# A change to a kernel

A Trainium2 kernel in Tile. Each change is traced through the code before it is run; then its result is given, and at the end why.

## The inputs

From the reference program:

~~~python
D_MODEL = 1024
BATCH = 1
SEQ = 512
DEPTH = 1
HEAD_DIM = 64
ATTN_HEADS = 8
DILATION_GROUPS = ((128, 1), (512, 4), (2048, 16))
N_GROUPS = len(DILATION_GROUPS)
ATTN_WIDTH = ATTN_HEADS * HEAD_DIM
QKV_WIDTH = N_GROUPS * ATTN_WIDTH
BLOCK = 128
ROPE_THETA = 10000.0
NEG_INF = -1e30
SSM_GROUP = 16
SSM_GROUPS = 32
SSM_WIDTH = SSM_GROUP * SSM_GROUPS
SSM_STATE = 64
DT_MIN = 1e-3
DT_MAX = 1e-1
N_BRANCH = 2
IN_WIDTH = 3 * QKV_WIDTH + SSM_WIDTH + N_BRANCH * D_MODEL
D_FF = -(-(8 * D_MODEL) // (3 * 256)) * 256
DN_ALPHA = (2.0 * DEPTH) ** 0.25
DN_BETA = (8.0 * DEPTH) ** -0.25
LN_EPS = 1e-5
kernel_name = "dilated_attn_s5_gated_hybrid_deepnorm"
~~~

The reference program's inputs, by name, type and shape:

~~~text
x: float32 [1, 512, 1024]
w_in: float32 [1, 1024, 7168]
b_gate: float32 [1, 2, 1024]
w_attn_br: float32 [1, 512, 1024]
w_ssm_br: float32 [1, 512, 1024]
w_out: float32 [1, 1024, 1024]
ssm_a_re: float32 [1, 32, 64]
ssm_a_im: float32 [1, 32, 64]
ssm_log_dt: float32 [1, 32]
ssm_b_re: float32 [1, 32, 64, 16]
ssm_b_im: float32 [1, 32, 64, 16]
ssm_c_re: float32 [1, 32, 16, 64]
ssm_c_im: float32 [1, 32, 16, 64]
ssm_d: float32 [1, 512]
w_glu: float32 [1, 512, 1024]
ln1_g: float32 [1, 1024]
ln1_b: float32 [1, 1024]
w_ff_gate: float32 [1, 1024, 2816]
w_ff_up: float32 [1, 1024, 2816]
w_ff_down: float32 [1, 2816, 1024]
ln2_g: float32 [1, 1024]
ln2_b: float32 [1, 1024]
~~~

## The kernel

This version passes the check below. Parts that the changes do not touch are left out, as marked.

~~~python
import math
from collections import deque
from contextlib import ExitStack
import numpy as np
import concourse.bass as bass
import concourse.tile as tile
from concourse import mybir
F32 = mybir.dt.float32
F32R = mybir.dt.float32r
I32 = mybir.dt.int32
AF = mybir.ActivationFunctionType
ALU = mybir.AluOpType
P = 128
S = 512
D = 1024
KT = D // P
NTT = S // P
DFF = 2816
NFF = DFF // P
NH = 8
NPAIR = 4
NG = 32
NGP = 16
ALPHA = 2.0 ** 0.25
EPS = 1e-5
RND = 12582912.0
NEG = -1e30
STEPS = [("u", 0, un, c) for un in range(2) for c in range(2)]
# ... lines 29 to 33 left out
N_GLU = len(STEPS)
N_BR = N_GLU + 4
N_OUT = N_BR + 8
N_FF = N_OUT + 8
N_DOWN = N_FF + 2 * NFF
NLAST = 4
A0, A1 = 17, 35
class Later:
    def __init__(self, eng):
        self.eng, self.ops = eng, deque()
    def __getattr__(self, name):
        fn = getattr(self.eng, name)
        return lambda *a, **k: self.ops.append((fn, a, k))
    def take(self, n):
        while n > 0 and self.ops:
            fn, a, k = self.ops.popleft()
            fn(*a, **k)
            n -= 1
    def take_from(self, other, n):
        for _ in range(n):
            self.ops.append(other.ops.popleft())
    def interleave(self, *others):
        sizes = [len(o.ops) for o in others]
        while any(o.ops for o in others):
            o = max(((len(o.ops) / max(s, 1), -j) for j, (o, s) in enumerate(zip(others, sizes))))
            self.ops.append(others[-o[1]].ops.popleft())
class Weights:
    def __init__(self, nc, pool, split):
        self.nc, self.split_to = nc, split
        self.units, self.raw, self.views = [], {}, {}
        self.free = deque((pool, n) for n in range(3))
        self.held = deque()
        self.pool = pool
        self.n_dma = self.n_split = 0
    def add(self, src, k, slot=None):
        self.units.append((src, k, slot))
    def load(self):
        m = self.n_dma
        if m == len(self.units):
            return
        self.n_dma += 1
        self.raw[m] = self.pool.tile([P, 2048], F32, tag="wraw", name=f"raw{m}", bufs=2)
        self.nc.sync.dma_start(self.raw[m], self.units[m][0])
    def take_slot(self, n):
        pool, j = self.free.popleft()
        self.held.append((pool, j))
        hi = pool.tile([P, 1024], F32R, tag=f"whi{j}", name=f"whi{j}_{n}", bufs=1)
        lo = pool.tile([P, 1024], F32R, tag=f"wlo{j}", name=f"wlo{j}_{n}", bufs=1)
        return hi, lo
    def put(self, n, hi, lo):
        k = self.units[n // 2][1]
        self.views[n] = tuple(z.rearrange("p (k c) -> p k c", k=k) for z in (hi, lo))
    def split(self):
        n = self.n_split
        if n == 2 * len(self.units):
            return
        self.n_split += 1
        m, u = divmod(n, 2)
        slot = self.units[m][2]
        if slot is None:
            hi, lo = self.take_slot(n)
        else:
            z = slot(f"w{n}", F32R)
            hi, lo = z[:, 0:1024], z[:, 1024:2048]
        self.split_to(hi, lo, self.raw[m][:, 1024 * u : 1024 * (u + 1)])
        self.put(n, hi, lo)
        if u == 1:
            del self.raw[m]
            self.load()
    def release(self):
        self.free.append(self.held.popleft())
        self.split()
def emit(ctx, tc, i, out):
    nc = tc.nc
    pe, dve, act, pool, sp = nc.tensor, nc.vector, nc.scalar, nc.gpsimd, nc.sync
    cp = ctx.enter_context(tc.tile_pool(name="cp", bufs=1))
    wp = ctx.enter_context(tc.tile_pool(name="wp", bufs=1))
    ap_ = ctx.enter_context(tc.tile_pool(name="ap_", bufs=4))
    ps = ctx.enter_context(tc.tile_pool(name="ps", bufs=1, space=bass.MemoryType.PSUM))
    dr = ctx.enter_context(tc.tile_pool(name="dr", bufs=1, space=bass.MemoryType.DRAM))
    def bank(n, name):
        return ps.tile([P, 512], F32, tag=f"b{n}", name=name)
    def ring(*ns):
        state = [0]
        def nxt(name):
            state[0] += 1
            return bank(ns[(state[0] - 1) % len(ns)], name)
        return nxt
    dense, scores, turned, outs = ring(0, 1, 2), ring(3, 4), ring(5, 6), ring(7)
    def split(hi, lo, src, scale=None):
        if scale is None:
            act.copy(hi, src)
            dve.tensor_tensor(lo, src, hi.bitcast(F32), op=ALU.subtract)
        else:
            act.mul(hi, src, scale)
            dve.scalar_tensor_tensor(lo, src, scale, hi.bitcast(F32), op0=ALU.mult, op1=ALU.subtract)
    def mm3(dst, a, b, first, last):
        pe.matmul(dst, a[0], b[0], start=first, stop=False)
        pe.matmul(dst, a[0], b[1], start=False, stop=False)
        pe.matmul(dst, a[1], b[0], start=False, stop=last)
    def act_pair(name):
        hi = [ap_.tile([P, 4, 512], F32R, tag="act", name=f"{name}_hi{j}") for j in range(2)]
        lo = [ap_.tile([P, 4, 512], F32R, tag="act", name=f"{name}_lo{j}") for j in range(2)]
        return hi, lo
    def kslice(pair, k, cols=slice(None)):
        return pair[0][k // 4][:, k % 4, cols], pair[1][k // 4][:, k % 4, cols]
    pa_ctx = ExitStack()
    pa = pa_ctx.enter_context(tc.tile_pool(name="pa", bufs=1))
    at = pa_ctx.enter_context(tc.tile_pool(name="at", bufs=2))
    def big(n, name, dt=F32):
        return pa.tile([P, 2048], dt, tag=f"big{n}", name=name)
    def gat(n, name, dt=F32):
        return pa.tile([P, 2048], dt, tag=f"gat{n}", name=name)
    w = Weights(nc, wp, split)
    w.add(None, 8)
    for n in range(2, N_GLU, 2):
        kind, g, un, _ = STEPS[n]
        if kind == "u":
# ... lines 152 to 155 left out
            w.add(i["w_in"][2 + 6 * g + 2 * "kqv".index(kind) + un], 4 if kind == "v" else 8)
    for un in range(2):
        w.add(i["w_glu"][un], 4)
    for un in range(4):
        w.add(i["w_br"][un], 4)
    for un in range(2):
        w.add(i["w_out"][un], 2)
    for un in range(2, 4):
        w.add(i["w_out"][un], 2, lambda name, dt: ffslot(name, dt))
    for f in range(NFF):
        w.add(i["w_gu"][f], 8)
    for f in range(NFF // 2):
        w.add(i["w_dn"][f], 1)
    warm = at.tile([P, 512], F32, tag="tv", name="warm")
    pool.memset(warm, 0.0)
    wb_ = dense("warm_b")
    wact = at.tile([P, 1], F32, tag="wact", name="wact", bufs=1)
    act.activation(wact, warm[:, 0:1], AF.Exp)
    for _ in range(4):
        pe.matmul(wb_, warm[:, 0:P], warm, start=True, stop=True)
    ident = cp.tile([P, P], F32, name="ident")
    xr = [big(4 + j, f"x_raw{j}") for j in range(2)]
    xp = act_pair("x")
    small = pa.tile([P, 3, NGP], F32, name="small")
    wu0 = big(0, "wu0_raw").rearrange("p (e k c) -> p e k c", e=2, k=8)
    wu0_src = i["w_in"][0].rearrange("p (e k c) -> p e k c", e=2, k=8)
    sp.dma_start(xr[0][:, 0:1024], i["xT"][:, 0:1024])
    act.dma_start(wu0[:, :, 0:4], wu0_src[:, :, 0:4])
    sp.dma_start(small, i["ssm_small"])
    sp.dma_start(xr[0][:, 1024:2048], i["xT"][:, 1024:2048])
    act.dma_start(wu0[:, :, 4:8], wu0_src[:, :, 4:8])
    sp.dma_start(xr[1][:, 0:1024], i["xT"][:, 2048:3072])
    sp.dma_start(xr[1][:, 1024:2048], i["xT"][:, 3072:4096])
    w.n_dma = 1
    w.n_split = 2
    w.load()
    rope = pa.tile([P, 2, 512], F32, name="rope")
    masks = pa.tile([P, 2, 256], F32, name="masks")
    bgate = pa.tile([P, 16], F32, name="bgate")
# ... lines 195 to 197 left out
    dmat = pa.tile([P, 8, 16], F32, name="dmat")
    sp.dma_start(sm, i["ssm_bc"])
    w.load()
    sp.dma_start(dmat, i["dmat"])
    sp.dma_start(bgate, i["bgate"])
    sp.dma_start(ident, i["ident"])
    sp.dma_start(rope, i["rope"])
    sp.dma_start(masks, i["masks"])
    late = Later(dve)
    t16s = big(8, "t16s").rearrange("p (n g) -> p n g", g=NGP)
    n16 = iter(range(128))
    def t16():
        return t16s[:, next(n16), :]
    def ts(o, a, s1, op0, s2=None, op1=None, eng=dve):
        if s2 is None:
            eng.tensor_scalar(o, a, s1, None, op0=op0)
        else:
            eng.tensor_scalar(o, a, s1, s2, op0=op0, op1=op1)
    def stt(o, a, s1, b, op0, op1, eng=dve):
        eng.scalar_tensor_tensor(o, a, s1, b, op0=op0, op1=op1)
    def tt(o, a, b, op, eng=dve):
        eng.tensor_tensor(o, a, b, op=op)
    def nearest(o, a, scale, eng):
        ts(o, a, scale, ALU.mult, eng=eng)
        ts(o, o, RND, ALU.add, eng=eng)
        ts(o, o, RND, ALU.subtract, eng=eng)
    def exp16(o, a, eng):
        w0, w1, w2, w3, w4, w5 = (t16() for _ in range(6))
        wi = t16().bitcast(I32)
        wj = t16().bitcast(I32)
        ts(w0, a, -160.0, ALU.max, 140.0, ALU.min, eng=eng)
        nearest(w1, w0, 1.4426950408889634, eng)
        stt(w2, w1, -0.693359375, w0, ALU.mult, ALU.add, eng=eng)
        ts(w4, w1, 0.5, ALU.mult, eng=eng)
        stt(w2, w1, 2.12194440e-4, w2, ALU.mult, ALU.add, eng=eng)
        ts(w4, w4, RND, ALU.add, eng=eng)
        ts(w3, w2, 1.9875691500e-4, ALU.mult, eng=eng)
        ts(w4, w4, RND, ALU.subtract, eng=eng)
        stt(w3, w3, 1.3981999507e-3, w2, ALU.add, ALU.mult, eng=eng)
        tt(w5, w1, w4, ALU.subtract, eng=eng)
        stt(w3, w3, 8.3334519073e-3, w2, ALU.add, ALU.mult, eng=eng)
        ts(wi, w4, 127.0, ALU.add, 8388608.0, ALU.mult, eng=eng)
        stt(w3, w3, 4.1665795894e-2, w2, ALU.add, ALU.mult, eng=eng)
        ts(wj, w5, 127.0, ALU.add, 8388608.0, ALU.mult, eng=eng)
        stt(w3, w3, 1.6666665459e-1, w2, ALU.add, ALU.mult, eng=eng)
        stt(w3, w3, 5.0000001201e-1, w2, ALU.add, ALU.mult, eng=eng)
        tt(w3, w3, w2, ALU.mult, eng=eng)
        stt(w3, w3, 1.0, w2, ALU.add, ALU.add, eng=eng)
        tt(w3, w3, wi.bitcast(F32), ALU.mult, eng=eng)
        tt(o, w3, wj.bitcast(F32), ALU.mult, eng=eng)
    def sincos16(a, parts):
        n, y, y2, s, c, q0, q1, q2, p0, p1 = (t16() for _ in range(10))
        r0, r1 = Later(dve), Later(dve)
        nearest(n, a, 0.6366197723675814, r0)
        stt(y, n, -1.5703125, a, ALU.mult, ALU.add, eng=r0)
# ... lines 253 to 255 left out
        tt(y2, y, y, ALU.mult, eng=r0)
        ts(s, y2, -1.9515295891e-4, ALU.mult, eng=r0)
        ts(c, y2, 2.443315711809948e-5, ALU.mult, eng=r0)
        stt(s, s, 8.3321608736e-3, y2, ALU.add, ALU.mult, eng=r0)
        stt(c, c, -1.388731625493765e-3, y2, ALU.add, ALU.mult, eng=r0)
        stt(s, s, -1.6666654611e-1, y2, ALU.add, ALU.mult, eng=r0)
        stt(c, c, 4.166664568298827e-2, y2, ALU.add, ALU.mult, eng=r0)
        tt(s, s, y, ALU.mult, eng=r0)
        stt(c, c, -0.5, y2, ALU.add, ALU.mult, eng=r0)
        tt(s, s, y, ALU.add, eng=r0)
        ts(c, c, 1.0, ALU.add, eng=r0)
        for _ in range(3):
            r1.ops.append(r0.ops.popleft())
        ts(q1, n, -0.5, ALU.add, eng=r1)
        nearest(q1, q1, 0.5, r1)
        stt(q2, q1, -2.0, n, ALU.mult, ALU.add, eng=r1)
        ts(q0, q1, -0.5, ALU.add, eng=r1)
        nearest(q0, q0, 0.5, r1)
        stt(q1, q0, -2.0, q1, ALU.mult, ALU.add, eng=r1)
        ts(q0, q2, -1.0, ALU.mult, 1.0, ALU.add, eng=r1)
        ts(q1, q1, -2.0, ALU.mult, 1.0, ALU.add, eng=r1)
        late.take_from(r1, 3)
        late.interleave(r0, r1, *parts)
        so, co = t16(), t16()
        tt(so, q0, s, ALU.mult, eng=late)
        tt(co, q0, c, ALU.mult, eng=late)
        tt(p0, q2, c, ALU.mult, eng=late)
        tt(p1, q2, s, ALU.mult, eng=late)
        tt(so, so, p0, ALU.add, eng=late)
        tt(co, co, p1, ALU.subtract, eng=late)
        tt(so, so, q1, ALU.mult, eng=late)
        tt(co, co, q1, ALU.mult, eng=late)
        return so, co
    def cmul(eng, dst_r, dst_i, ar, ai, br, bi, t0, t1):
        eng.tensor_tensor(dst_r, ar, br, op=ALU.mult)
        eng.tensor_tensor(t0, ai, bi, op=ALU.mult)
        eng.tensor_tensor(dst_i, ar, bi, op=ALU.mult)
        eng.tensor_tensor(t1, ai, br, op=ALU.mult)
        eng.tensor_tensor(dst_r, dst_r, t0, op=ALU.subtract)
        eng.tensor_tensor(dst_i, dst_i, t1, op=ALU.add)
    def bc(a, n):
        return a.unsqueeze(2).broadcast_to([P, NGP, n])
    ptmp = pa.tile([P, 2, NGP, 4], F32, name="ptmp")
    def powers(t, eng):
        for n0 in (1, 2, 4):
            lim = min(t.shape[3], 2 * n0 + 1)
            s, m = slice(n0 + 1, lim), lim - n0 - 1
            cmul(eng, t[:, 0, :, s], t[:, 1, :, s], t[:, 0, :, 1 : m + 1], t[:, 1, :, 1 : m + 1],
                 bc(t[:, 0, :, n0], m), bc(t[:, 1, :, n0], m), ptmp[:, 0, :, :m], ptmp[:, 1, :, :m])
    are, aim, ldt = (small[:, j, :] for j in range(3))
    dtt, er, cr, ci, den, w0, w1, w2, w3, w4 = (t16() for _ in range(10))
    pw = pa.tile([P, 2, NGP, 9], F32, name="pw")
    a8 = pa.tile([P, 2, NGP, 8], F32, name="a8")
    a64 = pa.tile([P, 2, NGP], F32, name="a64")
    neg = pa.tile([P, 2, NGP], F32, name="neg")
    pwn = pa.tile([P, NGP, 8], F32, name="pwn")
    a8n, a64n = neg[:, 0], neg[:, 1]
    ar1, ai1 = pw[:, 0, :, 1], pw[:, 1, :, 1]
    la, lb = Later(dve), Later(dve)
    exp16(dtt, ldt, la)
    tt(den, are, are, ALU.mult, eng=lb)
    tt(w0, aim, aim, ALU.mult, eng=lb)
    for z in (pw, a8):
        lb.memset(z[:, 0, :, 0], 1.0)
        lb.memset(z[:, 1, :, 0], 0.0)
    tt(den, den, w0, ALU.add, eng=lb)
    ts(bgate, bgate, 0.5, ALU.mult, eng=lb)
    lb.reciprocal(den, den)
    late.interleave(la, lb)
    tt(er, are, dtt, ALU.mult, eng=late)
    tt(dtt, aim, dtt, ALU.mult, eng=late)
    exp16(er, er, la)
    so, co = sincos16(dtt, [la])
    tt(ar1, er, co, ALU.mult, eng=late)
    tt(ai1, er, so, ALU.mult, eng=late)
    ts(w1, ar1, -1.0, ALU.add, eng=la)
    tt(w2, ai1, aim, ALU.mult, eng=la)
    tt(ci, ai1, are, ALU.mult, eng=la)
    tt(cr, w1, are, ALU.mult, eng=la)
    tt(w3, w1, aim, ALU.mult, eng=la)
    tt(cr, cr, w2, ALU.add, eng=la)
    tt(ci, ci, w3, ALU.subtract, eng=la)
    tt(cr, cr, den, ALU.mult, eng=la)
    tt(ci, ci, den, ALU.mult, eng=la)
    powers(pw, lb)
    bb = pa.tile([P, 2, NGP, 16], F32, name="bb")
    btmp = [zt[:, 256 * j : 256 * (j + 1)].rearrange("p (g h) -> p g h", g=NGP) for j in range(2)]
    b_raw = sm[:, 0].rearrange("p r (g h) -> p r g h", h=16)
    c_raw = sm[:, 1].rearrange("p r (g h) -> p r g h", h=16)
    cmul(la, bb[:, 0], bb[:, 1], bc(cr, 16), bc(ci, 16), b_raw[:, 0], b_raw[:, 1], *btmp)
    late.interleave(la, lb)
    ts(pwn, pw[:, 1, :, 0:8], -1.0, ALU.mult, eng=late)
    n_powers = len(late.ops)
    def step_powers():
        late.tensor_copy(a8[:, :, :, 1], pw[:, :, :, 8])
        powers(a8, late)
        cmul(late, a64[:, 0], a64[:, 1], a8[:, 0, :, 7], a8[:, 1, :, 7], a8[:, 0, :, 1], a8[:, 1, :, 1],
             ptmp[:, 0, :, 0], ptmp[:, 1, :, 0])
        ts(a8n, a8[:, 1, :, 1], -1.0, ALU.mult, eng=late)
        ts(a64n, a64[:, 1], -1.0, ALU.mult, eng=late)
    w.put(0, *w.take_slot(0))
    w.put(1, *w.take_slot(1))
    for q in range(4):
        for k in (2 * q, 2 * q + 1):
            split(xp[0][k // 4][:, k % 4, :], xp[1][k // 4][:, k % 4, :], xr[k // 4][:, 512 * (k % 4) : 512 * (k % 4) + 512])
            if q < 2:
                e, ks = k % 2, slice(4 * q, 4 * q + 4)
                split(w.views[e][0][:, ks], w.views[e][1][:, ks], wu0[:, e, ks])
            late.take(3)
    zds = [at.tile([P, 512], F32, tag="tv", name=f"zd{j}") for j in range(2)]
    def outer(eng, dst, a, b, bn, gh):
        nq = 1 if eng is pool else 2
        n = 8 // nq
        for q in range(nq):
# ... lines 370 to 372 left out
            z = (zt if nq == 1 else zds[q]).rearrange("p (g j h) -> p g j h", g=n, j=8)
            ar, ai = (a[:, r, gs].unsqueeze(2).broadcast_to(sh) for r in range(2))
            br, bi = (b[:, r, gs, 0:8].unsqueeze(3).broadcast_to(sh) for r in range(2))
            dre, dim = dst[:, ds, 0], dst[:, ds, 1]
            eng.tensor_tensor(dre, ar, br, op=ALU.mult)
            eng.tensor_tensor(z, ai, bi, op=ALU.mult)
            eng.tensor_tensor(dre, dre, z, op=ALU.subtract)
            if bn is not None:
                bm = bn[:, gs, 0:8].unsqueeze(3).broadcast_to(sh)
                eng.tensor_tensor(dim, ar, bm, op=ALU.mult)
            else:
# ... lines 384 to 386 left out
    def by_group(t):
        return t.rearrange("p (g r j h) -> p g r j h", g=8, r=2, j=8)
# ... lines 389 to 393 left out
    def pool_half():
        outer(pool, zss[0], bb, pw[:, :, :, 1:9], None, 0)
        outer(pool, cat[0], c_raw, pw, pwn, 0)
    def turn_b():
        for r in range(2):
            for par in range(2):
                sp.dma_start(bb2[64 * r : 64 * r + 64, par], bb[64 * par : 64 * par + 64, r])
    def turn_c(gh):
        ca[gh] = gat(1 + gh, f"cas{gh}").rearrange("p (a g e) -> p a g e", a=2, g=8)
        tf = cat[gh].rearrange("p g r j h -> p r g (j h)")
        for r in range(2):
            for par in range(2):
                sp.dma_start(ca[gh][64 * r : 64 * r + 64, par], tf[64 * par : 64 * par + 64, r])
    def make_pm(gh):
        pmT[gh] = big((0, 7)[gh], f"pmT{gh}").rearrange("p (g r m) -> p g r m", g=8, r=2)
        zf = zss[gh].rearrange("p g r j h -> p (g r) (j h)")
        pf = pmT[gh].rearrange("p g r m -> p (g r m)")
        for q in range(4):
            b = scores(f"pt{gh}{q}")
            for e in range(4):
                pe.transpose(b[:, 128 * e : 128 * e + 128], zf[:, 4 * q + e, :], ident)
            act.copy(pf[:, 512 * q : 512 * (q + 1)], b)
    kdr = dr.tile([NG, 16, 240], F32, name="kdr")
    tm = [None, None]
    def make_k():
        zer = pa.tile([16, 1, 112], F32, name="zer")
        pool.memset(zer, 0.0)
        sp.dma_start(kdr.rearrange("g h e -> h g e")[:, :, 0:112], zer.broadcast_to([16, NG, 112]))
        ksb = big(1, "ksb")[:, 0:1024].rearrange("p (a e) -> p a e", a=8)
        for q2 in range(2):
            b = turned(f"kb{q2}")
            for gq in range(4 * q2, 4 * q2 + 4):
                for q in range(4):
                    g = 4 * gq + q
                    gp, par = g // 2, g % 2
                    pe.matmul(b[32 * q : 32 * q + 16, 128 * (gq % 4) : 128 * (gq % 4) + 128],
                              bb2[:, par, gp, :], ca[gp // 8][:, par, gp % 8, :],
                              start=True, stop=True, tile_position=(0, 32 * q))
            for q in range(4):
                rows = slice(32 * q, 32 * q + 16)
                act.copy(ksb[rows, 4 * q2 : 4 * q2 + 4, :], b[rows].rearrange("p (g e) -> p g e", g=4))
        for q in range(4):
            rows = slice(32 * q, 32 * q + 16)
            dve.tensor_tensor(ksb[rows, :, 0:16], ksb[rows, :, 0:16], dmat[rows], op=ALU.add)
            sp.dma_start(kdr.rearrange("(a q) h e -> q h a e", q=4)[q][:, :, 112:240], ksb[rows])
        for j in range(2):
            tm[j] = big((6, 0)[j], f"tm{j}").rearrange("p (g m) -> p g m", g=16)
        for j in range(8):
            for h in range(2):
                sp.dma_start(tm[h][16 * (7 - j) : 16 * (7 - j) + 16],
                             kdr.rearrange("g h e -> h g e")[:, 16 * h : 16 * h + 16, 16 * (7 - j) : 16 * (7 - j) + 128])
    def proj_tile(ws, name, mid=None):
        b = dense(name)
        for k in range(KT):
            if k == 4 and mid:
                mid()
            mm3(b, (ws[0][:, k, :], ws[1][:, k, :]), kslice(xp, k), k == 0, k == KT - 1)
        return b
    udr = dr.tile([512, 512], F32, name="udr")
    ydr = dr.tile([512, 512], F32, name="ydr")
    ssm = {}
    def u_evac(b, n):
        act.copy(ssm["usb"][:, n, :].rearrange("p (j c) -> p c j", j=8), b.rearrange("p (c j) -> p c j", j=8))
    def u_first():
        ssm["usb"] = big(1, "usb").rearrange("p (q t) -> p q t", q=4)
        bs = [dense(f"pu0{e}") for e in range(2)]
        for q in range(4):
            for e in range(2):
                for k in (2 * q, 2 * q + 1):
                    mm3(bs[e], (w.views[e][0][:, k, :], w.views[e][1][:, k, :]), kslice(xp, k), k == 0, k == KT - 1)
        for e in range(2):
            u_evac(bs[e], e)
    def u_turn():
        sp.dma_start(udr.rearrange("(q p) t -> p q t", p=P), ssm["usb"])
        ssm["ut"] = big(2, "ut").rearrange("p (g c) -> p g c", g=NG)
        for j in range(8):
            sp.dma_start(ssm["ut"][16 * (7 - j) : 16 * (7 - j) + 16],
                         udr.rearrange("(g h) (j c) -> j h g c", h=16, j=8)[j])
    def state_inputs(r):
        ut = ssm["ut"]
        if r == 0:
            ssm["sst"] = big(8, "sst").rearrange("p (r g c) -> p r g c", r=2, g=NGP)
        for hf in range(2):
            b = (scores, turned)[r](f"sb{r}{hf}")
            for gp in range(8 * hf, 8 * hf + 8):
                for par in range(2):
                    pe.matmul(b[64 * par : 64 * par + 64, 64 * (gp % 8) : 64 * (gp % 8) + 64],
                              pmT[hf][:, gp % 8, r, 64 * par : 64 * par + 64], ut[:, 2 * gp + par, :],
                              start=True, stop=True)
            act.copy(ssm["sst"][:, r, 8 * hf : 8 * hf + 8, :], b.rearrange("p (g c) -> p g c", g=8))
    gx = pa.tile([P, 2, 8, NGP], F32, name="gx")
    e1 = pa.tile([P, 2, NGP], F32, name="e1")
    e2 = pa.tile([P, 2, NGP], F32, name="e2")
    def scan():
        sv = ssm["sst"].rearrange("p r g (b s) -> p r g b s", s=8)
        c1, c2 = (zt[:, 256 * j : 256 * (j + 1)].rearrange("p (r g b) -> p r g b", r=2, g=NGP) for j in range(2))
        sh4 = [P, 2, NGP, 8]
        m_r = a8[:, 0, :, 1].unsqueeze(1).unsqueeze(3).broadcast_to(sh4)
        m_i, m_n = (z.unsqueeze(2).broadcast_to(sh4[:1] + sh4[2:]) for z in (a8[:, 1, :, 1], a8n))
        for s in range(1, 8):
            last, cur = sv[:, :, :, :, s - 1], sv[:, :, :, :, s]
# ... lines 495 to 500 left out
        pool.tensor_copy(gx[:, :, 1, :], sv[:, :, :, 0, 7])
        q_r = a64[:, 0].unsqueeze(1).broadcast_to([P, 2, NGP])
        for b in range(1, 7):
            pool.tensor_tensor(e1, gx[:, :, b], q_r, op=ALU.mult)
# ... lines 505 to 509 left out
        hsh = [P, NGP, 8, 8]
        gr, gi = (gx[:, r].rearrange("p b g -> p g b").unsqueeze(3).broadcast_to(hsh) for r in range(2))
        qr, qi = (a8[:, r].unsqueeze(2).broadcast_to(hsh) for r in range(2))
        cmul(late, hst[:, 0], hst[:, 1], gr, gi, qr, qi,
             *(z.rearrange("p (g b s) -> p g b s", g=NGP, b=8) for z in (zt, prep[:, 0:1024])))
        for r in range(2):
            late.tensor_tensor(hst[:, r, :, :, 1:8], hst[:, r, :, :, 1:8], sv[:, r, :, :, 0:7], op=ALU.add)
        ssm["hst"] = hst
    def turn_s():
        late.take(100)
        h2 = big(8, "h2").rearrange("p (a g c) -> p a g c", a=2, g=NGP)
        hf = ssm["hst"].rearrange("p r g b s -> p r g (b s)")
        for r in range(2):
            for par in range(2):
                sp.dma_start(h2[64 * r : 64 * r + 64, par], hf[64 * par : 64 * par + 64, r])
        ssm["h2"] = h2
    def ssm_out(q):
        if q == 0:
            ssm["ysb"] = gat(0, "ysb").rearrange("p (g c) -> p g c", g=NG)
        ysb, ut, h2 = ssm["ysb"], ssm["ut"], ssm["h2"]
        b = turned(f"yb{q}")
        for gl in range(8):
            g = 8 * q + gl
            gp, par = g // 2, g % 2
            d = b[:, 64 * gl : 64 * gl + 64]
            pe.matmul(d, tm[g // 16][:, g % 16, :], ut[:, g, :], start=True, stop=False)
            pe.matmul(d, ca[gp // 8][:, par, gp % 8, :], h2[:, par, gp, :], start=False, stop=True)
        y2 = at.tile([P, 512], F32, tag="sw", name=f"y2_{q}")
# ... lines 538 to 541 left out
        stt(ysb[:, 8 * q : 8 * q + 8, :].rearrange("p g c -> p (g c)"), y2, 1.0, b, ALU.add, ALU.mult)
    def turn_y():
        yv = ydr.rearrange("(g h) (i c) -> i h g c", h=16, i=8)
        for j in range(8):
            sp.dma_start(yv[j], ssm["ysb"][16 * j : 16 * j + 16])
        ssm["ych"] = gat(3, "ych")
        sp.dma_start(ssm["ych"].rearrange("p (q t) -> p q t", q=4), ydr.rearrange("(q p) t -> p q t", p=P))
    st = [pa.tile([P, 2, 4, NH], F32, name=f"st{j}") for j in range(2)]
    oa = [None, None]
    def qk_tile(dv, ws, g, hp, name, mid):
        b = proj_tile(ws, f"p{name}{hp}", mid)
        sw = at.tile([P, 512], F32, tag="sw", name=f"sw{name}{hp}")
        cq = at.tile([P, 512], F32, tag="cq", name=f"cq{name}{hp}")
        dve.stream_shuffle(sw, b, list(range(16, 32)) + list(range(16)))
        tt(cq, b, rope[:, 0, :], ALU.mult)
        (dve if g < 2 else pool).tensor_tensor(sw, sw, rope[:, 1, :], op=ALU.mult)
        if g == 0:
            tt(dv[:, hp, :], cq, sw, ALU.add)
        else:
            tt(dv[:, hp, :].rearrange("p (r n) -> p n r", r=4), cq.rearrange("p (n r) -> p n r", r=4),
               sw.rearrange("p (n r) -> p n r", r=4), ALU.add)
# ... lines 563 to 578 left out
    def attn_keys(kind, blk):
        if kind == 0:
            return [(qkv[0], kb) for kb in range(max(blk - 1, 0), blk + 1)]
        return [(qkv[1], blk), (qkv[2], blk)]
    def attn_scores(kind, h, b2):
        hp, hh = h // 2, h % 2
# ... lines 585 to 605 left out
        for blk, ks, n, so, mk in pts:
            sx = at.tile([P, 256], F32, tag="sx", name=f"sx{kind}{h}{blk}")
            pt = at.tile([P, 256], F32, tag="pt", name=f"pt{kind}{h}{blk}")
            mneg, zsum = st[kind][:, 0, blk, h : h + 1], st[kind][:, 1, blk, h : h + 1]
            dve.tensor_tensor_reduce(sx[:, :n], so, mk, -0.125, 3e38, ALU.add, ALU.min, mneg)
            act.activation(pt[:, :n], sx[:, :n], AF.Exp, bias=mneg, scale=-1.0, accum_out=zsum)
            res.append((blk, ks, n, pt))
        units[kind, h, b2] = res
    def attn_turn(kind, h, b2):
# ... lines 615 to 620 left out
        tv = at.tile([P, 512], F32, tag="tv", name=f"tv{kind}{h}{b2}")
        if pts[0][2] == 256:
            act.copy(tv, tb)
        else:
            act.copy(tv[:, 0:128], tb[:, 0:128])
            act.copy(tv[:, 256:512], tb[:, 256:512])
        units[kind, h, b2] = pts, tv
    def attn_values(kind, h, b2):
        hp, hh = h // 2, h % 2
        pts, tv = units.pop((kind, h, b2))
        if hh == 0 and b2 == 0:
            units["o", kind] = outs(f"o{kind}{hp}")
        ob = units["o", kind]
        for e, (blk, ks, n, _) in enumerate(pts):
            for c, (z, kb) in enumerate(ks):
                o = 256 * e + 128 * c
                pe.matmul(ob[64 * hh : 64 * hh + 64, 128 * blk : 128 * blk + 128],
                          z[2][:, kb, 64 * h : 64 * h + 64], tv[:, o : o + 128],
                          start=(c == 0), stop=(c == len(ks) - 1))
        if hh == 1 and b2 == 1:
            if hp == 0:
                oa[kind] = big((8, 3)[kind], f"oa{kind}").rearrange("p (q t) -> p q t", q=4)
            act.copy(oa[kind][:, hp, :], ob)
    merged = {}
    def merge_stats():
        sel = at.tile([8, NPAIR, P], F32, tag="sw", name="sel")
        sp.dma_start(sel, i["sel"])
        stt_ = big(0, "sts")
        sts = [[stt_[0:8, 512 * (2 * k + e) : 512 * (2 * k + e + 1)] for e in range(2)] for k in range(2)]
        for kind in range(2):
            for e in range(2):
# ... lines 652 to 654 left out
                if kind == 0:
                    dve.tensor_copy(sts[kind][e], b[0:8])
                else:
                    dve.tensor_copy(sts[kind][e].rearrange("p (n r) -> p r n", r=4),
                                    b[0:8].rearrange("p (r n) -> p r n", r=4))
        mg = at.tile([8, 512], F32, tag="sw", name="mg")
        zg = at.tile([8, 512], F32, tag="cq", name="zg")
        tt(mg, sts[0][0], sts[1][0], ALU.min)
        for kind in range(2):
            tt(sts[kind][0], mg, sts[kind][0], ALU.subtract)
            act.activation(sts[kind][0], sts[kind][0], AF.Exp)
            tt(sts[kind][1], sts[kind][0], sts[kind][1], ALU.mult)
        tt(zg, sts[0][1], sts[1][1], ALU.add)
        dve.reciprocal(zg, zg)
        selr = at.tile([8, NPAIR, P], F32R, tag="tv", name="selr")
        dve.tensor_copy(selr, sel)
        hl = big(2, "whl", F32R)
        whl = [[hl[0:8, 512 * (2 * k + e) : 512 * (2 * k + e + 1)] for e in range(2)] for k in range(2)]
        for kind in range(2):
            tt(sts[kind][0], sts[kind][0], zg, ALU.mult)
            split(whl[kind][0], whl[kind][1], sts[kind][0])
        merged.update(sel=selr, w=whl)
        for j, n in ((5, "h"), (6, "l")):
            merged[n] = big(j, f"at{n}", F32R).rearrange("p (q t) -> p q t", q=4)
    def merge_pair(hp):
        wb = [turned(f"wb{hp}{k}") for k in range(2)]
        for kind in range(2):
            for e in range(2):
                pe.matmul(wb[kind], merged["sel"][:, hp, :], merged["w"][kind][e], start=(e == 0), stop=(e == 1))
        tt(oa[0][:, hp, :], oa[0][:, hp, :], wb[0], ALU.mult)
        a1 = at.tile([P, 512], F32, tag="cq", name=f"a1{hp}")
        tt(a1.rearrange("p (n r) -> p n r", r=4), oa[1][:, hp, :].rearrange("p (r n) -> p n r", r=4),
           wb[1].rearrange("p (n r) -> p n r", r=4), ALU.mult)
        tt(a1, a1, oa[0][:, hp, :], ALU.add)
        split(merged["h"][:, hp, :], merged["l"][:, hp, :], a1)
    gts = [None] * 4
    def gate_tile(ws, un, c, mid):
        ch = 2 * un + c
        if ch % 4 == 0:
            gts[ch // 4] = gat((1, 2, 0, 3)[ch // 4], f"gt{ch // 4}").rearrange("p (q t) -> p q t", q=4)
        b = proj_tile(ws, f"pg{ch}", mid)
        act.activation(gts[ch // 4][:, ch % 4, :], b, AF.Tanh, bias=bgate[:, ch : ch + 1], scale=0.5)
    gluin = {}
    def split_y():
        yh, yl = (big(j, f"y{n}", F32R) for j, n in ((4, "h"), (1, "l")))
        split(yh, yl, ssm["ych"], 0.5)
        gluin["y"] = [z.rearrange("p (q t) -> p q t", q=4) for z in (yh, yl)]
    qkv = [None] * 3
    fill = {}
    def at_step(n, fn, *a):
        fill.setdefault(n, []).append((fn, a))
    def run_fill(n):
        for fn, a in fill.pop(n, ()):
            fn(*a)
    def at_dve():
        outer(late, zss[1], bb, pw[:, :, :, 1:9], None, 1)
        outer(late, cat[1], c_raw, pw, pwn, 1)
        step_powers()
    for n in range(5, 18):
        at_step(0.5 * n, late.take, 4)
    at_step(3.5, u_turn)
    at_step(4, turn_b)
    at_step(5.5, make_pm, 0)
    at_step(6, make_pm, 1)
    at_step(7, state_inputs, 0)
    at_step(7.5, state_inputs, 1)
    at_step(8, turn_c, 0)
    at_step(8, turn_c, 1)
    at_step(8.5, scan)
    at_step(10.5, make_k)
    for n in range(28, 31):
        at_step(0.5 * n, late.take, 3)
    at_step(15, turn_s)
    for q in range(4):
        at_step(17.5 + 0.5 * q, ssm_out, q)
    at_step(19.5, turn_y)
    order = [(2 * hp + hh, b2) for hp in range(NPAIR) for b2 in range(2) for hh in range(2)]
    for kind, first in ((0, A0), (1, A1)):
        for j, o in enumerate(order):
            at_step(first + j + 2, attn_values, kind, *o)
            at_step(first + j + 1, attn_turn, kind, *o)
            at_step(first + j, attn_scores, kind, *o)
    at_step(51.5, split_y)
    at_step(53, merge_stats)
    for hp in range(NPAIR):
        at_step(N_GLU - 1 + hp + 0.5, merge_pair, hp)
    late.take(20)
    w.split()
    u_first()
    late.take(25)
    w.release()
    w.release()
    late.take(200)
    pool_half()
    at_dve()
    for n in range(2, N_GLU):
        kind, g, un, c = STEPS[n]
        def mid(n=n):
            run_fill(n)
        if kind == "u":
            u_evac(proj_tile(w.views[n], f"pu{un}{c}", mid), 2 * un + c)
        elif kind == "g":
            gate_tile(w.views[n], un, c, mid)
        else:
            if un == 0 and c == 0:
                dv = big({"k": (4, 1, 0), "q": (5, 2, 5), "v": (3, 7, 6)}[kind][g], f"{kind}{g}")
                if qkv[g] is None:
# ... lines 762 to 767 left out
                qk_tile(dv, w.views[n], g, 2 * un + c, f"{kind}{g}", mid)
        if kind != "v":
            w.release()
        elif c == 1:
            w.release()
            w.release()
        run_fill(n + 0.5)
    gh_, gl_ = (big(j, f"g{n}", F32R).rearrange("p (q t) -> p q t", q=4) for j, n in ((7, "h"), (0, "l")))
    glu = ring(0, 1, 2, 3)
    for n in range(4):
        ws = w.views[N_GLU + n]
        bs = []
        for e in range(2):
            b = glu(f"gl{n}{e}")
            co = slice(128 * e, 128 * e + 128)
            for k in range(4):
                mm3(b, (ws[0][:, k, co], ws[1][:, k, co]), (gluin["y"][0][:, k, :], gluin["y"][1][:, k, :]), k == 0, k == 3)
            bs.append(b)
        th = at.tile([P, 512], F32, tag="sw", name=f"th{n}")
        act.activation(th, bs[1], AF.Tanh, scale=0.5)
        stt(th, th, 1.0, bs[0], ALU.add, ALU.mult)
        split(gh_[:, n, :], gl_[:, n, :], th, 0.5)
        w.release()
        run_fill(N_GLU + n + 0.5)
    mx = act_pair("mix")
    for u in range(4):
        bank0 = (4, 0)[u % 2]
        bb_ = [[bank(bank0 + 2 * e + c, f"b{'as'[e]}{2 * u + c}") for c in range(2)] for e in range(2)]
        for e in range(2):
            ws = w.views[N_BR + 2 * u + e]
            src = ((merged["h"], merged["l"]), (gh_, gl_))[e]
            for c in range(2):
                co = slice(128 * c, 128 * c + 128)
                for k in range(4):
                    mm3(bb_[e][c], (ws[0][:, k, co], ws[1][:, k, co]), (src[0][:, k, :], src[1][:, k, :]), k == 0, k == 3)
            if e == 0:
                w.release()
        for c in range(2):
            ch = 2 * u + c
            t0, t1 = gts[ch // 4][:, ch % 4, :], gts[2 + ch // 4][:, ch % 4, :]
            m2 = at.tile([P, 512], F32, tag="sw", name=f"m2{ch}")
            m1 = at.tile([P, 512], F32, tag="cq", name=f"m1{ch}")
            stt(m1, t0, 1.0, bb_[0][c], ALU.add, ALU.mult)
            stt(m2.rearrange("p (c i) -> p c i", i=8), t1.rearrange("p (c i) -> p c i", i=8), 1.0,
                bb_[1][c].rearrange("p (i c) -> p c i", i=8), ALU.add, ALU.mult)
            (dve if u == 3 else pool).tensor_tensor(m1, m1, m2, op=ALU.add)
            hi, lo = kslice(mx, ch)
            split(hi, lo, m1, 0.5)
        w.release()
    pa_ctx.close()
    pb = ctx.enter_context(tc.tile_pool(name="pb", bufs=1))
    bt = ctx.enter_context(tc.tile_pool(name="bt", bufs=2))
    w.free.extend((pb, n) for n in range(3, 5))
    def ffslot(name, dt=F32):
        return pb.tile([P, 2048], dt, tag="ff", name=name, bufs=11)
    xn = [ffslot(f"xn{j}").rearrange("p (t d) -> p t d", t=2) for j in range(2)]
    lnb = ffslot("lnb").rearrange("p (e d) -> p e d", e=2)
    for j in range(2):
        act.dma_start(xn[j], i["x"].rearrange("(t p) d -> p t d", p=P)[:, 2 * j : 2 * j + 2, :])
    act.dma_start(lnb, i["ln1"].unsqueeze(0).broadcast_to([P, 2, D]))
    hn = pb.tile([P, NTT, D], F32, name="hn")
    epsb = pb.tile([P, 1], F32, name="epsb")
    pool.memset(epsb, -0.5)
    def rstd(mv):
        ts(mv[:, 2:3], mv[:, 1:2], EPS, ALU.add)
        pool.tensor_tensor(mv[:, 3:4], mv[:, 2:3], epsb, op=ALU.pow)
    def normalize(z, mv, ln, shared, done=None):
        if shared:
            nm = bt.tile([P, 1], F32, tag="nm", name="nm")
            stt(nm, mv[:, 0:1], -1.0, mv[:, 3:4], ALU.mult, ALU.mult)
        for e in (1, 0) if shared else (0, 1):
            cs = slice(512 * e, 512 * e + 512)
            if shared and e == 1:
                act.activation(z[:, cs], z[:, cs], AF.Identity, bias=nm, scale=mv[:, 3:4])
                pool.tensor_tensor(z[:, cs], z[:, cs], ln[:, 0, cs], op=ALU.mult)
                pool.tensor_tensor(z[:, cs], z[:, cs], ln[:, 1, cs], op=ALU.add)
            else:
                stt(z[:, cs], z[:, cs], mv[:, 0:1], ln[:, 0, cs], ALU.subtract, ALU.mult)
                stt(z[:, cs], z[:, cs], mv[:, 3:4], ln[:, 1, cs], ALU.mult, ALU.add)
                if done and not shared:
                    done(cs)
        if done and shared:
            done(slice(0, 512))
            done(slice(512, 1024))
    bst1 = [bt.tile([P, 2, 6], F32, name=f"bsta{t}", bufs=1) for t in range(NTT)]
    hp_ = tuple([ffslot(f"h{n}{j}", F32R).rearrange("p (k t) -> p k t", k=4) for j in range(2)] for n in "hl")
    def wo_mm(d, n, t):
        ws = w.views[N_OUT + n]
        for k in range(2):
            kk = 2 * (n % 4) + k
            mm3(d, kslice(mx, kk, slice(128 * t, 128 * t + 128)), (ws[0][:, k, :], ws[1][:, k, :]), kk == 0, kk == KT - 1)
    def wo_out(d, t, e):
        cs = slice(512 * e, 512 * e + 512)
        stt(hn[:, t, cs], xn[t // 2][:, t % 2, cs], ALPHA, d, ALU.mult, ALU.add)
        dve.bn_stats(bst1[t][:, e, :], hn[:, t, cs])
    hturn = ring(4, 5, 6, 7)
    def turn_h(t):
        z = hn[:, t, :]
        tsl = slice(128 * t, 128 * t + 128)
        for j in range(2):
            b = hturn(f"hb{t}{j}")
            for e in range(4):
                k = 4 * j + e
                pe.transpose(b[:, 128 * e : 128 * e + 128], z[:, 128 * k : 128 * k + 128], ident)
            split(hp_[0][j][:, :, tsl], hp_[1][j][:, :, tsl], b.rearrange("p (e c) -> p e c", e=4))
    od = [bank(4 + t, f"wo0{t}") for t in range(NTT)]
    for n in range(4):
        for t in range(NTT):
            wo_mm(od[t], n, t)
        if n < 3:
            w.release()
            if n < 2:
                w.split()
    for t in range(NTT):
        wo_out(od[t], t, 0)
    od = [bank(t, f"wo1{t}") for t in range(NTT)]
    w.release()
    for t in range(NTT):
        for n in range(4, 8):
            wo_mm(od[t], n, t)
            if t == 3 and n == 5:
                turn_h(1)
        if t == 2:
            turn_h(0)
        wo_out(od[t], t, 1)
        mv = bt.tile([P, 4], F32, tag="mv", name=f"mva{t}")
        dve.bn_aggr(mv[:, 0:2], bst1[t])
        rstd(mv)
        normalize(hn[:, t, :], mv, lnb, t < 3)
        if t < 3:
            w.split()
    ffs = []
    fb = {}
    def ff_mm(f, e, cs):
        if (f, e) not in fb:
            fb[f, e] = bank((2 * f + e) % 8, f"fg{f}{e}")
        ws = w.views[N_FF + 2 * f + e]
        for k in range(KT):
            mm3(fb[f, e][:, cs], (ws[0][:, k, :], ws[1][:, k, :]), kslice(hp_, k, cs), k == 0, k == KT - 1)
    def ff_gate(f):
        if f % 2 == 0:
            if f < 14:
                slot = ffslot(f"ff{f // 2}", F32R)
                ffs.append(slot.rearrange("p (e c t) -> p e c t", e=2, c=2))
            else:
                slot = ap_.tile([P, 4, 512], F32R, tag="act", name=f"ff{f // 2}")
                ffs.append(slot.rearrange("p (e c) t -> p e c t", e=2))
        cur = ffs[-1]
        th = bt.tile([P, 512], F32, tag="fth", name=f"fth{f}")
        act.activation(th, fb[f, 0], AF.Tanh, scale=0.5)
        stt(th, th, 1.0, fb[f, 0], ALU.add, ALU.mult)
        tt(th, th, fb[f, 1], ALU.mult)
        split(cur[:, 0, f % 2, :], cur[:, 1, f % 2, :], th, 0.5)
    for n in range(4):
        ff_mm(n // 2, n % 2, slice(0, 256))
        if n in (0, 2):
            turn_h(2 + n // 2)
    for n in range(4):
        ff_mm(n // 2, n % 2, slice(256, 512))
# ... lines 927 to 934 left out
    lnb2 = ffslot("lnb2").rearrange("p (e d) -> p e d", e=2)
    act.dma_start(lnb2, i["ln2"].unsqueeze(0).broadcast_to([P, 2, D]))
    acc = [[bank((4 + 2 * t + e) % 8, f"dn{t}{e}") for e in range(2)] for t in range(NTT)]
    def down(k, t, cs):
        f, c = k // 2, k % 2
        ws = w.views[N_DOWN + k]
        e, o = cs.start // 512, cs.start % 512
        mm3(acc[t][e][:, o : o + cs.stop - cs.start],
            (ffs[f][:, 0, c, 128 * t : 128 * t + 128], ffs[f][:, 1, c, 128 * t : 128 * t + 128]),
            (ws[0][:, 0, cs], ws[1][:, 0, cs]), k == 0, k == NFF - 1)
    for k in range(NFF - NLAST):
        for t in range(NTT):
            for e in range(2):
                down(k, t, slice(512 * e, 512 * e + 512))
        w.release()
    for t in range(NTT):
        z = hn[:, t, :]
        last = t == NTT - 1
        bst = bt.tile([P, 3, 6], F32, tag="bst", name=f"bstb{t}")
        mv = bt.tile([P, 4], F32, tag="mv", name=f"mvb{t}")
        for e in range(2):
# ... lines 956 to 958 left out
            stt(z[:, cs], z[:, cs], ALPHA, acc[t][e], ALU.mult, ALU.add)
            dve.bn_stats(bst[:, e, :], z[:, cs])
        dve.bn_aggr(mv[:, 0:2], bst[:, 0:2])
        rstd(mv)
        normalize(z, mv, lnb2, not last,
                  lambda cs: sp.dma_start(out[128 * t : 128 * t + 128, cs], z[:, cs]))
def constants():
    f32 = np.float32
# ... lines 967 to 981 left out
    sel = np.zeros((8, NPAIR, P), f32)
    for hp in range(NPAIR):
        for m in range(P):
            sel[2 * hp + m // 64, hp, m] = 1.0
    return {"rope": rope, "masks": masks, "sel": sel, "ident": np.eye(P, dtype=f32)}
def layout(a):
# ... lines 988 to 997 left out
    def units(m, nk, cols):
        k, c = m.shape
        t = m.reshape(k // (nk * P), nk, P, c // cols, cols).transpose(0, 3, 2, 1, 4)
        return np.ascontiguousarray(t.reshape(-1, P, nk * cols))
    def pairs(m, nk, cols):
        k, c = m.shape
        t = m.reshape(nk, P, c // (2 * cols), 2, cols).transpose(2, 1, 3, 0, 4)
        return t.reshape(-1, P, 2 * nk * cols)
# ... lines 1006 to 1008 left out
    def state(m):
        return m.reshape(NGP, 2, 64, *m.shape[2:]).transpose(1, 2, 0, *range(3, m.ndim + 1)).reshape(P, NGP, *m.shape[2:])
    are, aim = state(a["ssm_a_re"][0]), state(a["ssm_a_im"][0])
# ... lines 1012 to 1028 left out
def build(inputs):
    import concourse.bacc as bacc
    a = {k: np.asarray(v) for k, v in inputs.items()}
    arrays = {f"in_{k}": np.ascontiguousarray(v) for k, v in {**layout(a), **constants()}.items()}
    nc = bacc.Bacc("TRN2", target_bir_lowering=False, num_devices=1)
    aps = {k[3:]: nc.dram_tensor(k, v.shape, mybir.dt.from_np(v.dtype), kind="ExternalInput").ap()
           for k, v in arrays.items()}
    out = nc.dram_tensor("out_dram", (S, D), F32, kind="ExternalOutput").ap()
    with tile.TileContext(nc) as tc:
        with ExitStack() as ctx:
            with tc.manual_schedule():
                emit(ctx, tc, aps, out)
    return nc, arrays
def kernel(**inputs):
    from concourse.bass_utils import run_bass_kernel_spmd
    nc, arrays = build(inputs)
    r = run_bass_kernel_spmd(nc, [arrays], core_ids=[0])
    return np.asarray(r.results[0]["out_dram"]).reshape(1, S, D)
~~~

## The check

Each version is built for the chip and then run in the instruction-level simulator with its race detector on. The run must end, and the outputs must be finite and agree with the reference within bounds. A version can fail by a data race, a semaphore race, a deadlock, NaN or inf, wrong values, a read of memory that it has not written, or a refusal by the build. The simulator fills memory that was never written with NaN and refuses most reads of bytes that still belong to an earlier tile. Tile gives a tile its slot at its first write; tiles of one tag take their slots in the order in which the code first writes them, while other ready work may be reordered; a deadlock over slots is found when the kernel is built.

## Change 1, to the kernel above

~~~diff
--- before.py
+++ after.py
@@ -171,7 +171,7 @@
     wb_ = dense("warm_b")
     wact = at.tile([P, 1], F32, tag="wact", name="wact", bufs=1)
     act.activation(wact, warm[:, 0:1], AF.Exp)
-    for _ in range(4):
+    for _ in range(3):
         pe.matmul(wb_, warm[:, 0:P], warm, start=True, stop=True)
     ident = cp.tile([P, P], F32, name="ident")
     xr = [big(4 + j, f"x_raw{j}") for j in range(2)]
@@ -319,7 +319,6 @@
         lb.memset(z[:, 0, :, 0], 1.0)
         lb.memset(z[:, 1, :, 0], 0.0)
     tt(den, den, w0, ALU.add, eng=lb)
-    ts(bgate, bgate, 0.5, ALU.mult, eng=lb)
     lb.reciprocal(den, den)
     late.interleave(la, lb)
     tt(er, are, dtt, ALU.mult, eng=late)
@@ -347,6 +346,7 @@
     ts(pwn, pw[:, 1, :, 0:8], -1.0, ALU.mult, eng=late)
     n_powers = len(late.ops)
     def step_powers():
+        ts(bgate, bgate, 0.5, ALU.mult, eng=late)
         late.tensor_copy(a8[:, :, :, 1], pw[:, :, :, 8])
         powers(a8, late)
         cmul(late, a64[:, 0], a64[:, 1], a8[:, 0, :, 7], a8[:, 1, :, 7], a8[:, 0, :, 1], a8[:, 1, :, 1],
@@ -415,10 +415,10 @@
             act.copy(pf[:, 512 * q : 512 * (q + 1)], b)
     kdr = dr.tile([NG, 16, 240], F32, name="kdr")
     tm = [None, None]
+    zer = pa.tile([16, 1, 112], F32, name="zer")
+    pool.memset(zer, 0.0)
+    act.dma_start(kdr.rearrange("g h e -> h g e")[:, :, 0:112], zer.broadcast_to([16, NG, 112]))
     def make_k():
-        zer = pa.tile([16, 1, 112], F32, name="zer")
-        pool.memset(zer, 0.0)
-        sp.dma_start(kdr.rearrange("g h e -> h g e")[:, :, 0:112], zer.broadcast_to([16, NG, 112]))
         ksb = big(1, "ksb")[:, 0:1024].rearrange("p (a e) -> p a e", a=8)
         for q2 in range(2):
             b = turned(f"kb{q2}")
@@ -714,30 +714,30 @@
         at_step(0.5 * n, late.take, 4)
     at_step(3.5, u_turn)
     at_step(4, turn_b)
-    at_step(5.5, make_pm, 0)
-    at_step(6, make_pm, 1)
-    at_step(7, state_inputs, 0)
-    at_step(7.5, state_inputs, 1)
-    at_step(8, turn_c, 0)
-    at_step(8, turn_c, 1)
-    at_step(8.5, scan)
-    at_step(10.5, make_k)
-    for n in range(28, 31):
+    at_step(7, make_pm, 0)
+    at_step(7, make_pm, 1)
+    at_step(8, state_inputs, 0)
+    at_step(8.5, state_inputs, 1)
+    at_step(9, turn_c, 0)
+    at_step(9, turn_c, 1)
+    at_step(9.5, scan)
+    at_step(11.5, make_k)
+    for n in range(30, 33):
         at_step(0.5 * n, late.take, 3)
-    at_step(15, turn_s)
+    at_step(16.5, turn_s)
     for q in range(4):
-        at_step(17.5 + 0.5 * q, ssm_out, q)
-    at_step(19.5, turn_y)
+        at_step(18.5 + 0.5 * q, ssm_out, q)
+    at_step(20.5, turn_y)
     order = [(2 * hp + hh, b2) for hp in range(NPAIR) for b2 in range(2) for hh in range(2)]
     for kind, first in ((0, A0), (1, A1)):
         for j, o in enumerate(order):
             at_step(first + j + 2, attn_values, kind, *o)
             at_step(first + j + 1, attn_turn, kind, *o)
             at_step(first + j, attn_scores, kind, *o)
-    at_step(51.5, split_y)
-    at_step(53, merge_stats)
+    at_step(52, merge_stats)
+    at_step(51, split_y)
     for hp in range(NPAIR):
-        at_step(N_GLU - 1 + hp + 0.5, merge_pair, hp)
+        at_step(N_GLU - 1.5 + hp, merge_pair, hp)
     late.take(20)
     w.split()
     u_first()
@@ -783,6 +783,7 @@
             for k in range(4):
                 mm3(b, (ws[0][:, k, co], ws[1][:, k, co]), (gluin["y"][0][:, k, :], gluin["y"][1][:, k, :]), k == 0, k == 3)
             bs.append(b)
+        run_fill(N_GLU + n)
         th = at.tile([P, 512], F32, tag="sw", name=f"th{n}")
         act.activation(th, bs[1], AF.Tanh, scale=0.5)
         stt(th, th, 1.0, bs[0], ALU.add, ALU.mult)
@@ -822,9 +823,6 @@
         return pb.tile([P, 2048], dt, tag="ff", name=name, bufs=11)
     xn = [ffslot(f"xn{j}").rearrange("p (t d) -> p t d", t=2) for j in range(2)]
     lnb = ffslot("lnb").rearrange("p (e d) -> p e d", e=2)
-    for j in range(2):
-        act.dma_start(xn[j], i["x"].rearrange("(t p) d -> p t d", p=P)[:, 2 * j : 2 * j + 2, :])
-    act.dma_start(lnb, i["ln1"].unsqueeze(0).broadcast_to([P, 2, D]))
     hn = pb.tile([P, NTT, D], F32, name="hn")
     epsb = pb.tile([P, 1], F32, name="epsb")
     pool.memset(epsb, -0.5)
@@ -878,24 +876,30 @@
             w.release()
             if n < 2:
                 w.split()
+            if n == 1:
+                for j in range(2):
+                    sp.dma_start(xn[j], i["x"].rearrange("(t p) d -> p t d", p=P)[:, 2 * j : 2 * j + 2, :])
+                sp.dma_start(lnb, i["ln1"].unsqueeze(0).broadcast_to([P, 2, D]))
     for t in range(NTT):
         wo_out(od[t], t, 0)
     od = [bank(t, f"wo1{t}") for t in range(NTT)]
     w.release()
+    mvs = [bt.tile([P, 4], F32, name=f"mva{t}", bufs=1) for t in range(NTT)]
     for t in range(NTT):
         for n in range(4, 8):
             wo_mm(od[t], n, t)
-            if t == 3 and n == 5:
-                turn_h(1)
+            if t == 2 and n == 5:
+                turn_h(0)
+        wo_out(od[t], t, 1)
+        dve.bn_aggr(mvs[t][:, 0:2], bst1[t])
+        rstd(mvs[t])
         if t == 2:
-            turn_h(0)
-        wo_out(od[t], t, 1)
-        mv = bt.tile([P, 4], F32, tag="mv", name=f"mva{t}")
-        dve.bn_aggr(mv[:, 0:2], bst1[t])
-        rstd(mv)
-        normalize(hn[:, t, :], mv, lnb, t < 3)
-        if t < 3:
-            w.split()
+            continue
+        if t == 3:
+            turn_h(1)
+            normalize(hn[:, 2, :], mvs[2], lnb, True)
+        normalize(hn[:, t, :], mvs[t], lnb, t < 3)
+        w.split()
     ffs = []
     fb = {}
     def ff_mm(f, e, cs):
~~~

### Trace

1. Inventory, in diff order:
- Warm-up: `range(4)` becomes `range(3)`, bank `b0` or another dense bank, no reader.
- The `bgate` halving moves from `lb` to the head of `step_powers` (queue `late`, DVE).
- `zer`, its memset and the fill of `kdr[..., 0:112]` move out of `make_k`; the DMA goes from SP to ACT.
- Fill steps: `make_pm` 7, `state_inputs` 8/8.5, `turn_c` 9, `scan` 9.5, `make_k` 11.5, takes 15..16, `turn_s` 16.5, `ssm_out` 18.5..20, `turn_y` 20.5 (tags `big0,1,2,6,7,8`, `gat0..3`, banks 3..6).
- `split_y` 51, `merge_stats` 52, `merge_pair` at `N_GLU - 1.5 + hp`; a `run_fill(N_GLU + n)` is added.
- Loads of `xn`, `lnb` go from ACT to SP, after n == 1 of the first wo loop (tag `ff`, 11 slots).
- `mvs`: four [P, 4] tiles; `turn_h`, `normalize` and `w.split()` are reordered.

2. Warm-up. Every trip has `start=True, stop=True` and nothing reads `wb_`. One trip fewer changes no value.

3. Late queue: does one more operation leave `a8n` or `a64n` unissued when `scan` is emitted? The initial takes are 8*3 + 20 + 25 + 200 = 269. The main chain (two `exp16` of 22, `sincos16` of about 55, the coefficients, `powers(pw)` 18, `cmul` 6) is near 155, so it is empty before `at_dve`. Then `step_powers` gives 1 (bgate) + 1 copy + 18 for `powers(a8)` + 6 + 2 = 28. `outer` is partly left out; if its hidden imaginary part completes the usual product, it has 6 operations per q, 2 q, 2 calls: 24. The total is 52. Takes are at 2.5, 3, ..., 8.5: 13 * 4 = 52. The queue is just empty at 8.5, and `scan` is at 9.5. In the earlier order the take at 8.5 also preceded `scan`, with 51 queued. The capacity is exact, so the margin is thin but sufficient on that count.

4. `bgate`: the first reader is `gate_tile`, `bias=bgate[:, ch : ch + 1]`. The 7168 input columns make 56 steps of 128, of which 16 are gates. Gates overwrite `gat1` (`cas0`), which `ssm_out` needs to 19, so they come late. The scale is the 25th late operation, issued at take 7, step 5.5. Scaled once, before use.

5. `make_pm` at 7 needs `zss[1]`, the first 12 late operations. The take at 7 was appended earlier in the list, making 40 issued. `turn_c(1)` at 9 needs `cat[1]`, operation 24, issued by then. `make_pm` cycles banks 3 and 4, each copied out by ACT; `proj_tile` accumulates in a bank among 0..2, so a mid call does not disturb its group.

6. `kdr`: `zer` is a [16, 1, 112] tile in the same pool, written by Pool's memset before the ACT DMA reads it. ACT may issue a plain HWDGE copy. The destination view is [16, 32, 112] and the source broadcasts to the same. The later SP writes cover 112:240, and SP readers of `kdr` cross both. The Trainium skill's DMA page says a queue does not order a reading DMA behind a writing one; a completion wait is needed. `kdr` is a DRAM tile, so the dependency tracking puts a wait on both writers, and it does not depend on the issuing engine.

7. Does the SSM delay collide with projections? With u at 0..3 and groups of 12 steps (the list is left out, the order guessed), k1 = 16, v1 = 18, q1 = 20, k2 = 28.
- `big1`: `ksb` at 11.5, k1 first written at 16 after its projection.
- `big2`: `ut` is last read by `ssm_out(3)` at 20. `run_fill(20)` is the mid at k == 4; `tt(dv...)`, the first write of q1, follows it. The `big(2)` call comes earlier, but the slot is given at the write. The read is therefore emitted first.
- `big8`: `sst`, then `h2` at 16.5, then `oa[0]` at hp 0, hh 1, b2 1: j = 3, step 22. The last `h2` read is at 20.
- `big0`: `pmT0` last read 8.5, `tm1` written 11.5, read to 20, k2 at 28.
- `big7`: `pmT1` read to 8.5, v1 at 18.
The tags of `zss`, `cat` and `hst` are unseen and not guessed.

8. `scan` adds 6 + 2 = 8 late operations; three takes of 3 plus `late.take(100)` in `turn_s` issue them before its DMAs read `hst`. `ssm_out` at 18.5 follows; `turn_y` at 20.5 follows the last `ysb` write at 20.

9. Attention end, kind 1: last scores 50, turn 51, values 52. `split_y` at 51 writes `big4` (k0, scores done at 32) and `big1` (k1, done at 50). It reads `ych`, made at 20.5. Can `gts[3]` on `gat3` come first? The read moved earlier, which only widens that gap.
`merge_stats` at 52 is appended after `attn_values`, so the last values go first. It overwrites `big0` and `big2` (k2, q1: last read 50) and reads `st`, complete at 50. `atl` on `big6` is first written in `merge_pair`, after v2's last read at 52.

10. `merge_pair` keys are 54.5, 55.5, 56.5, 57.5. The main loop runs up to 55.5 and the GLU loop runs 56.5 and 57.5. The new integer `run_fill` finds no entry. `oa[1]` is complete at 52. Banks 5 and 6 are apart from `glu`'s 0..3. `selr` keeps one `tv` slot; no later `tv` is requested.

11. `ff` slots: `xn` 2 + `lnb` 1 + four late `w_out` halves + `hp_` 4 = 11 = `bufs`. Whatever the first-write order, all fit, and `ffs[0]` comes after the `w_out` halves and `xn` are finished with. The SP loads are emitted before the first `wo_out` reads `xn`. They wait only on earlier work, such as that of `pa` readers, so SP waits on nothing later in the program.

12. Second wo loop. `mvs[t]` copies the naming and `bufs=1` pattern of `bst1`; growth is 128 bytes a partition.
- t = 0: out, stats, normalize 0, split. t = 1 the same.
- t = 2: `turn_h(0)` after n == 5 reads `hn[0]`, normalized; banks 4, 5, evacuated by `wo_out(..., 0)`. Then `continue`.
- t = 3: `turn_h(1)` on banks 6, 7; normalize 2, whose `mvs[2]` was filled at t = 2; normalize 3; split.
Splits total 3, as before, so `N_FF + 0..3` exist for `ff_mm`. The first `ff_mm` reads columns 0:256, produced by `turn_h(0)` and `turn_h(1)`; `turn_h(2)` and `turn_h(3)` come after both normalizes. The `nm` tag has two slots and is used in order.

13. Weighing: no certain fault appears. The riskiest access is `ut` read by `ssm_out(3)` at step 20 in the very step whose q1 takes `big2`; it closes on `mid` running inside `proj_tile`, before `tt(dv[:, hp, :]...)`. Next is the exact 52-operation count before `scan`. What remains is hidden tag placement. The forecast is a pass.

Verdict before the run: it passes the check (chance of passing: 85 in 100).

### Result

The version passed the check.

## Why change 1 passed

A near version deadlocked:

~~~text
DeadlockException: Deadlock detected!
Tile raw29_3624 (needed by I-3625, InstDMACopy from kernel.py::76) is waiting for a slot of tag 'wraw' of pool 'wp' (bufs=2); all of that tag's slots are held by raw27_3385, raw28_3496.
Tile gt3_3588 (needed by I-3619, InstActivation from kernel.py::696) is waiting for a slot of tag 'gat3' of pool 'pa' (bufs=1); all of that tag's slots are held by ych_1693.
If the tiles on a line above must be live at the same time, raise bufs= for their tag or give some of them another tag.
  line 1048, in kernel: nc, arrays = build(inputs)
  line 1041, in build: with tile.TileContext(nc) as tc:
~~~

From that version to this one:

~~~diff
--- before.py
+++ after.py
@@ -735,6 +735,6 @@
             at_step(first + j + 1, attn_turn, kind, *o)
             at_step(first + j, attn_scores, kind, *o)
-    at_step(51.5, merge_stats)
-    at_step(53, split_y)
+    at_step(52, merge_stats)
+    at_step(51, split_y)
     for hp in range(NPAIR):
         at_step(N_GLU - 1.5 + hp, merge_pair, hp)
~~~

The fragile place is `gat3`, a tag with one slot. `turn_y` writes `ych` into it, `split_y` is its last reader, and `gate_tile` later takes it for `gt3` at `ch` 12. `IN_WIDTH` 7168 over 128 gives 56 steps. The `STEPS` order is left out, but if the 16 gate tiles come last they are 40 to 55, so `gt3` is first written at step 52, after that step's mid fill. `at_step(51, split_y)` emits the last read of `ych` before that write. The near version had `at_step(53, split_y)`. Its message shows `gt3_3588` waiting for `gat3`, held by `ych_1693`: the write waited for a slot whose release depended on reads emitted later. The activation there is the gate's. The second wait, `raw29` for `wraw`, likely follows: the splits that free `raw27` and `raw28` sit behind the blocked gate work. The deciding rule comes from the stated slot behaviour and the message: in a manually scheduled kernel, on a one-slot tag, the old tile's reads on the engine that writes the new tile must precede that tile's first write in emission order. `merge_stats` also moved, from 51.5 to 52. The message names none of its tiles, and no run with only one of the two moves is shown.

On a chip. No chip run of this version is shown, and a pass in the simulator leaves that open.

The trace in hindsight. The forecast was right. Step 9 decided it: it asked whether `gts[3]` on `gat3` could come before the read of `ych`. It answered only by "The read moved earlier", true from 51.5 to 51, without placing `gt3`'s first write at 52. Step 13 then ranked `ut` on `big2` as riskiest and never named `gat3`. Step 3 is false in two counts: `sincos16` "about 55" is 35 printed operations plus three left-out lines, and the chain "near 155" is 125 printed plus those lines. The 269 takes still empty it. Steps 3, 4 and 5 used an assumed six operations per `outer` trip; steps 4 and 7 rested on a guessed `STEPS` order. The pass settles those doubts for this build only.

To carry over. When a fill step moves in a manually scheduled kernel, check for each one-slot tag that the old tile's last read is still emitted before the next tile's first write. Compute both step numbers rather than only the direction of the move.
